# A change to a kernel

A Trainium2 kernel in raw Bass. Each change is traced through the code before it is run; then its result is given, and at the end why.

## The inputs

From the reference program:

~~~python
D_MODEL = 1024
BATCH = 1
SEQ = 256
DEPTH = 2
GRID_W = 64
CTX_LEN = 256
N_HEADS = 8
N_KV_HEADS = 2
HEAD_DIM = 64
GROUP = N_HEADS // N_KV_HEADS
WINDOW = 128
BLOCK = 128
ROPE_BASE = 10000.0
ROPE_FREQS = HEAD_DIM // 4
CONF_W = 256
CONF_K = 31
SC_W = 256
SC_K = 3
FN_W = 256
FN_GROUPS = 4
FN_GROUP_W = FN_W // FN_GROUPS
N_BRANCH = 4
Q_W = N_HEADS * HEAD_DIM
KV_W = N_KV_HEADS * HEAD_DIM
IN_SIZES = (Q_W, KV_W, KV_W, 2 * CONF_W, SC_W, SC_W, SC_W, FN_W, N_BRANCH * D_MODEL)
IN_W = Q_W + 2 * KV_W + 2 * CONF_W + 3 * SC_W + FN_W + N_BRANCH * D_MODEL
D_FF = 2816
FFN_K = 3
EPS = 1e-6
NEG_INF = -1e30
kernel_name = "hybrid_parallel_mixer_dit_block"
_drawn_inputs = setup_inputs
def setup_inputs(seed: int = 0) -> dict:
    key = jax.random.key(seed)
    ks = jax.random.split(key, 25)
    D = D_MODEL
    def nrm(k, shape, s):
        return jax.random.normal(k, shape, jnp.float32) * s
    return {
        "x": nrm(ks[0], (BATCH, SEQ, D), 1.0),
        "c": nrm(ks[1], (BATCH, D), 1.0),
        "ctx": nrm(ks[2], (BATCH, CTX_LEN, D), 1.0),
        "c_ctx": nrm(ks[3], (D,), 1.0),
        "w_ada": nrm(ks[4], (DEPTH, D, 6 * D), 0.5 * D ** -0.5),
        "b_ada": nrm(ks[5], (DEPTH, 6 * D), 0.02),
        "g_mix": 1.0 + nrm(ks[6], (DEPTH, D), 0.02),
        "w_in": nrm(ks[7], (DEPTH, D, IN_W), D ** -0.5),
        "attn_sink": nrm(ks[8], (DEPTH, N_HEADS), 1.0),
        "conf_dw_w": nrm(ks[9], (DEPTH, CONF_K, CONF_W), CONF_K ** -0.5),
        "conf_dw_b": nrm(ks[10], (DEPTH, CONF_W), 0.02),
        "conf_ln_g": 1.0 + nrm(ks[11], (DEPTH, CONF_W), 0.02),
        "conf_ln_b": nrm(ks[12], (DEPTH, CONF_W), 0.02),
        "sc_w": nrm(ks[13], (DEPTH, SC_K, SC_W), SC_K ** -0.5),
        "w_br_attn": nrm(ks[14], (DEPTH, Q_W, D), Q_W ** -0.5),
        "w_br_conf": nrm(ks[15], (DEPTH, CONF_W, D), CONF_W ** -0.5),
        "w_br_sconv": nrm(ks[16], (DEPTH, SC_W, D), SC_W ** -0.5),
        "w_br_fourier": nrm(ks[17], (DEPTH, FN_W, D), FN_W ** -0.5),
        "w_out": nrm(ks[18], (DEPTH, D, D), D ** -0.5),
        "g_ffn": 1.0 + nrm(ks[19], (DEPTH, D), 0.02),
        "w_up": nrm(ks[20], (DEPTH, D, 2 * D_FF), D ** -0.5),
        "ffn_dw_w": nrm(ks[21], (DEPTH, FFN_K, D_FF), FFN_K ** -0.5),
        "ffn_dw_b": nrm(ks[22], (DEPTH, D_FF), 0.02),
        "w_down": nrm(ks[23], (DEPTH, D_FF, D), D_FF ** -0.5),
        "g_final": 1.0 + nrm(ks[24], (D,), 0.02),
    }
def setup_inputs(seed=0):
    import zlib
    import numpy as np
    out = dict(_drawn_inputs(seed))
    spreads = {}
    factors = {'ctx': 3.307,
     'g_mix': 4.827,
     'attn_sink': 8.0,
     'conf_dw_b': 64.0,
     'conf_ln_g': 200.0,
     'conf_ln_b': 200.0,
     'g_ffn': 20.199,
     'ffn_dw_b': 29.533,
     'g_final': 23.077}
    for name, (base, spread) in spreads.items():
        noise = np.random.default_rng([zlib.crc32(name.encode()), seed]).standard_normal(out[name].shape)
        drawn = base * np.exp(spread * noise) if base else spread * noise
        out[name] = __import__('jax').numpy.asarray(drawn.astype(out[name].dtype))
    for name, factor in factors.items():
        out[name] = (out[name] * factor).astype(out[name].dtype)
    return out
~~~

## The kernel

This version passes the check below. Parts that the changes do not touch are left out, as marked.

~~~python
from contextlib import ExitStack
import concourse.bass as bass
from concourse import mybir
F32 = mybir.dt.float32
F32R = mybir.dt.float32r
ALU = mybir.AluOpType
ACT = mybir.ActivationFunctionType
AX = mybir.AxisListType
P = 128
D = 1024
DEPTH = 2
SEQ = 256
CTX = 256
KD = D // P
# ... lines 15 to 17 left out
CONF_W, CONF_K = 256, 31
SC_W, SC_K = 256, 3
FN_W = 256
D_FF = 2816
HALF_FF = D_FF // 2 // P
EPS = 1e-6
NT = SEQ + CTX
PAD = (CONF_K - 1) // 2
SLOTS = 4
AHEAD = 3
TAPS = 2 * CONF_K
ADA_A, ADA_B = 16, 32
ADA_L = ADA_A + ADA_B
PHASES = [("in", 18, 8), ("fn", 8, 10), ("sc", 8, 10), ("at", 12, 8), ("cf", 8, 10), ("out", 8, 8),
          ("up0", 22, 8), ("dn0", 8, HALF_FF), ("up1", 22, 8), ("dn1", 8, HALF_FF)]
START, SIZE, LEN = {}, [], {}
for _name, _count, _tiles in PHASES:
    START[_name] = len(SIZE)
    LEN[_name] = _count
# ... lines 37 to 58 stand in the diff
MAT, _at = {}, 0
for _name, _n in [("ident", 128), ("mean", 128), ("rot", 128), ("mask0", 128), ("mask1", 128),
# ... lines 61 to 63 left out
NMAT = _at
class Step:
    def __init__(self, n, idx, i=None):
        self.n, self.idx, self.i = n, idx, i
        self.slot = n % SLOTS
    def up(self, base, per=4):
        return base if self.i is None else base + per * self.i
    def filled(self, item, ahead=0):
        p = PLACE[(item, self.n + ahead)]
        per = 0 if self.i is None else (PLACE[(item, self.n + ahead + SLOTS)] - p) * 16 // SLOTS
        return p % SLOTS, self.up(16 * (p // SLOTS + 1), per)
def walk(eng, layer, name, step, lead=0, skip=0, keep=0):
    first, count = layer * PER_LAYER + START[name], LEN[name]
    if lead:
        skip = max(skip, -(-lead // SLOTS))
# ... lines 79 to 85 stand in the diff
            for j in range(SLOTS):
                step(Step(first + j, j, i))
        lead = 0
    for idx in range(max(lead, groups * SLOTS), count):
        step(Step(first + idx, idx))
def program(nc, io):
    ctx = ExitStack()
    with ctx:
# ... lines 94 to 97 left out
        def place(name, shape, dt=F32):
            size = 4
            for s in shape:
                size *= s
            offset = top[0]
            top[0] += -(-size // 32) * 32
            return at(name, shape, dt, offset)
        SLOT = HALF_FF * P
# ... lines 106 to 111 stand in the diff
        h_lo = place("h_lo", [KD, NT], F32R)
        y_off = top[0]
        y_hi = place("y_hi", [8, NT], F32R)
        y_lo = place("y_lo", [8, NT], F32R)
        yc_hi = place("yc_hi", [2, NT], F32R)
        yc_lo = place("yc_lo", [2, NT], F32R)
# ... lines 118 to 121 left out
        glu = place("glu", [2, 2, SEQ + 2 * PAD])
        acc = place("acc", [2, NT])
# ... lines 124 to 126 left out
        sqb = place("sqb", [NT])
        sqa = place("sqa", [NT])
        mat = place("mat", [NMAT])
        vec = place("vec", [NVEC])
        csil = place("csil", [KD, 2])
        mod = place("mod", [2, ADA_L, 2])
        gsc = place("gsc", [2, 2, KD])
# ... lines 134 to 150 left out
        psA = [ctx.enter_context(nc.psum_tensor(f"psA{b}", [P, 512], F32)) for b in range(4)]
        psB = [ctx.enter_context(nc.psum_tensor(f"psB{b}", [P, 512], F32)) for b in range(4)]
        def sem(name):
            return ctx.enter_context(nc.semaphore(name))
        raw_full = [sem(f"raw_full{s}") for s in range(SLOTS)]
        mats_in, vecs_in, x_full, x_again, stored = map(sem, ("mats_in", "vecs_in", "x_full", "x_again", "stored"))
# ... lines 157 to 162 stand in the diff
        pads, rot, rope, fc_mm, fc, fn_mm, fn_head, fn_rest = map(sem, (
            "pads", "rot", "rope", "fc_mm", "fc", "fn_mm", "fn_head", "fn_rest"))
        sc_step, sc_head, sc_rest, sigd = map(sem, ("sc_step", "sc_head", "sc_rest", "sigd"))
        s_mm, negm, expd, den, pn, t_mm, pt, o_mm, o_head, o_rest = map(sem, (
            "s_mm", "negm", "expd", "den", "pn", "t_mm", "pt", "o_mm", "o_head", "o_rest"))
        tap, ln_mean, ln_xc, ln_sq, ln_var, ln_root, ln_inv, ln_n, ln_silu, ln_head, ln_rest = map(sem, (
            "tap", "ln_mean", "ln_xc", "ln_sq", "ln_var", "ln_root", "ln_inv", "ln_n", "ln_silu", "ln_head",
            "ln_rest"))
        prod, m_sum, m_head, m_rest = map(sem, ("prod", "m_sum", "m_head", "m_rest"))
# ... lines 172 to 174 left out
        def V(name, i):
            return vec[:, VEC[name] + i:VEC[name] + i + 1]
        def Vd(name, i):
            return vec[:, bass.ds(VEC[name] + i, 1)]
        def streams(layer):
            return 2 if layer == 0 else 1
        def both(ap, T):
            return ap.rearrange("p (s t) -> p s t", s=T // SEQ)
# ... lines 183 to 194 left out
        U0 = [0, NU[0]]
        block = ctx.enter_context(nc.Block())
# ... lines 197 to 274 stand in the diff
                sp.dma_start(io["out"][:, kk, :], y_out[:, kk, :]).then_inc(stored, 16)
            sp.wait_ge(stored, 16 * KD)
        @block.gpsimd
# ... lines 278 to 283 stand in the diff
                w0 = w_hi[:, st.slot, tile * P:(tile + 1) * P]
                w1 = w_lo[:, st.slot, tile * P:(tile + 1) * P]
                pe.matmul(out, w0, hi, start=first, stop=False)
                pe.matmul(out, w0, lo, start=False, stop=False)
                return pe.matmul(out, w1, hi, start=False, stop=last)
            def begin(st):
                pe.wait_ge(rest_done, st.up(st.n + 1))
                if st.n >= SLOTS:
                    pe.wait_ge(evac, st.up(st.n - SLOTS + 1))
            def from_h(st, T, out):
# ... lines 294 to 309 stand in the diff
                for st in sts:
                    begin(st)
                for kk in range(count):
                    pe.wait_ge(ready[0], ready[1] + kk + 1)
                    for st in sts:
                        mm = product(psA[st.slot][:, 0:T], st, kk, hi[:, kk, 0:T], lo[:, kk, 0:T],
                                     kk == 0, kk == count - 1)
                        if kk == count - 1:
                            mm.then_inc(chunk_done, 1)
            def norm_stat(layer, which, T):
                pe.wait_ge(sq_sum, 7 * (2 * layer + which + 1))
# ... lines 321 to 334 stand in the diff
                    begin(st)
                    if idx == 5:
                        for tb in range(NT // P):
# ... lines 338 to 378 left out
                for j in range(len(un) + 2):
# ... lines 380 to 393 left out
                    if j >= 2:
# ... lines 395 to 400 left out
                        for b in range(nk):
                            mm = pe.matmul(psB[pair % 2][64 * half:64 * half + 64, 0:P],
# ... lines 403 to 410 stand in the diff
                        pe.wait_ge(pn, u0 + j)
                        if j >= 3:
                            pe.wait_ge(pt, u0 + j - 2)
                        for b in range(nk):
# ... lines 415 to 425 stand in the diff
                        mm = product(psB[st.slot][:, 0:T], st, KD + c, hi[:, c, 0:T], lo[:, c, 0:T],
                                     c == 0, c == tiles - 1)
# ... lines 428 to 445 stand in the diff
                        if idx == 11:
                            pe.wait_ge(ln_root, layer + 1)
                        for half, ps in enumerate((psA, psB)):
                            for c in range(4):
                                mm = product(ps[st.slot][:, 0:T], st, 4 * half + c, y_hi[:, 4 + c, 0:T],
                                             y_lo[:, 4 + c, 0:T], c == 0, c == 3)
                    mm.then_inc(chunk_done, 1)
                    if idx == 6:
                        pe.wait_ge(ln_sq, 2 * layer + 2)
                        pe.wait_ge(evac, m0)
                        for c, sq in enumerate((sqb, sqa)):
# ... lines 457 to 463 stand in the diff
                        mm = product(psA[st.slot][:, 0:T], st, kk, mg_hi[:, kk, 0:T], mg_lo[:, kk, 0:T],
                                     kk == 0, kk == KD - 1)
                    mm.then_inc(chunk_done, 1)
                lead(layer, "out", T, KD, mg_hi, mg_lo, (m_rest, 8 * layer))
# ... lines 468 to 503 stand in the diff
        def _(act):
            def head(st, tiles):
# ... lines 506 to 508 left out
                act.wait_ge(raw_full[r], full)
                if st.n >= 1:
                    act.wait_ge(chunk_done, st.up(st.n))
# ... lines 512 to 522 left out
            def norm(layer, which, T):
# ... lines 524 to 526 left out
                act.activation(sqb[:, 0:T], psB[0][:, 0:T], ACT.Sqrt, bias=V("eps", 0)).then_inc(root, 1)
                for kk in range(KD):
                    act.wait_ge(ht, 8 * r + kk + 1)
                    for s in range(T // SEQ):
                        cols = slice(s * SEQ, (s + 1) * SEQ)
# ... lines 532 to 537 stand in the diff
            act.wait_ge(x_full, 64)
# ... lines 539 to 542 left out
            for layer in range(DEPTH):
                n0 = layer * PER_LAYER
# ... lines 545 to 673 left out
        def _(dve):
            def rest(st, tiles):
# ... lines 676 to 679 left out
                dve.wait_ge(head_done, st.up(st.n + AHEAD + 1))
                dve.tensor_tensor(w_lo[:, s, 0:tiles * P], raw[:, r, 0:tiles * P],
# ... lines 682 to 701 stand in the diff
                    dve.wait_ge(sq_done, count + 1)
                    if o > 1:
                        dve.wait_ge(sq_sum, 7 * r + o - 1)
                    dve.tensor_tensor(sqa[:, 0:T], sqa[:, 0:T], sqb[:, 0:T], ALU.add).then_inc(sq_sum, 1)
            def norm(layer, which, T):
                r = 2 * layer + which
# ... lines 708 to 714 stand in the diff
                            dve.wait_ge(h_rest, 8 * r + kk - 1)
# ... lines 716 to 731 left out
            dve.tensor_scalar(nsink[:, :], vec[:, VEC["sink"]:VEC["sink"] + DEPTH * N_HEADS], -1.0, None, ALU.mult)\
# ... lines 733 to 747 stand in the diff
                    dve.memset(cx[:, :, :, :], 0.0).then_inc(pads, 1)
                    dve.memset(glu[:, :, :, :], 0.0).then_inc(pads, 1)
                    dve.wait_ge(pads, 4)
                for idx in range(LEN["in"]):
                    st = Step(n0 + idx, idx)
                    rest(st, size(st, "in"))
                    ps = psA[st.slot]
# ... lines 755 to 811 left out
                for c in range(2):
# ... lines 813 to 830 stand in the diff
                        s, qi, t, half = un[j]
# ... lines 832 to 837 left out
                        dve.tensor_scalar(small[:, j % 2, 1:2], small[:, j % 2, 0:1], -HEAD ** -0.5,
                                          nsink[:, h:h + 1], ALU.mult, ALU.min).then_inc(negm, 1)
                    if 1 <= j <= len(un):
# ... lines 841 to 847 left out
                        dve.wait_ge(den, 2 * (u0 + j))
# ... lines 849 to 855 stand in the diff
                        pair = (j - 4) // 2
                        s, qi, t, _ = un[2 * pair]
                        c0 = SEQ * s + P * qi
# ... lines 859 to 866 stand in the diff
                        return X[:, st_o, c0:c0 + T]
                    return X[:, bass.ds(st_o, 1), c0:c0 + T].rearrange("p a t -> p (a t)")
                def branch(name, b):
                    def step(st):
# ... lines 871 to 874 left out
                        dve.wait_ge(sigd, st.up(34 * layer + 2 + 8 * b + st.idx + 1))
                        dve.wait_ge(chunk_done, st.up(st.n + 1))
                        ps, sg = psB[st.slot][:, 0:T], sig[st.n % 2][:, 0:T]
                        if b == 0:
                            dve.tensor_tensor(dyn_sum(o), ps, sg, ALU.mult).then_inc(evac, 1)
                        else:
                            g = 8 * (b - 1) + st.idx
                            if g >= 2:
                                dve.wait_ge(m_sum, st.up(24 * layer + g - (st.idx > 0)))
                            t = tmp[st.n % 2][:, 0:T]
# ... lines 885 to 890 stand in the diff
                    dve.tensor_tensor(mg_lo[:, o, 0:T], branch_sum(layer, o), mg_hi[:, o, 0:T].bitcast(F32),
# ... lines 892 to 895 left out
                for idx in range(LEN["at"]):
# ... lines 897 to 903 left out
                    if idx % 3 == 2:
                        for half, ps in enumerate((psA, psB)):
# ... lines 906 to 911 left out
                            dve.tensor_tensor(t, ps[st.slot][:, 0:T], sig[half][:, 0:T], ALU.mult)\
                                .then_inc(*((evac, 3) if half else (prod, 1)))
                        for half in range(2):
                            o = idx // 3 * 2 + half
                            if half == 0:
                                dve.wait_ge(prod, 4 * layer + idx // 3 + 1)
# ... lines 918 to 923 stand in the diff
                        dve.wait_ge(ln_inv, layer + 1)
# ... lines 925 to 935 left out
                def residual(name, which, r, ada_col):
                    def step(st):
# ... lines 938 to 942 left out
                        for s in range(S):
                            cols = slice(s * SEQ, (s + 1) * SEQ)
                            old = x_in if layer == 0 and name == "out" else X
                            if st.i is None:
                                dst, src = X[:, st.idx, cols], old[:, st.idx, cols]
                                g = mod[:, layer, ada_col + st.idx, s:s + 1]
                            else:
                                dst = X[:, bass.ds(o, 1), cols].rearrange("p a t -> p (a t)")
                                src = dst
# ... lines 952 to 957 stand in the diff
                for idx in range(LEN["out"]):
                    residual("out", 1, 2 * layer + 1, 16)(Step(n0 + START["out"] + idx, idx))
                add_square(8 * (2 * layer + 1) + 7, T)
                norm(layer, 1, T)
                for f in range(2):
                    p0 = HALF_FF * (2 * layer + f)
                    def hidden_rest(st, pair, b):
                        dve.wait_ge(hid_head, st.up(p0 + pair + 1, 2))
# ... lines 966 to 968 left out
                    def lift(st):
# ... lines 970 to 975 left out
                        if st.idx % 2 == 0:
# ... lines 977 to 979 left out
                            dve.tensor_scalar(t3, p3, Vd("ffn_w", st.up(w + 1, 6)), None, ALU.mult).then_inc(cv, 1)
                            dve.wait_ge(cv, st.up(c0 + 1, 4))
                            dve.scalar_tensor_tensor(t3[:, :, 1:SEQ], p3[:, :, 0:SEQ - 1], Vd("ffn_w", st.up(w, 6)),
                                                     t3[:, :, 1:SEQ], ALU.mult, ALU.add).then_inc(cv, 1)
                            dve.wait_ge(cv, st.up(c0 + 2, 4))
                            dve.scalar_tensor_tensor(t3[:, :, 0:SEQ - 1], p3[:, :, 1:SEQ],
                                                     Vd("ffn_w", st.up(w + 2, 6)), t3[:, :, 0:SEQ - 1],
                                                     ALU.mult, ALU.add).then_inc(evac, 1)
# ... lines 988 to 994 stand in the diff
                        walk(dve, layer, name, residual(name, 1, None, 40), keep=AHEAD)
# ... lines 996 to 999 left out
            dve.wait_ge(root, 2 * DEPTH + 1)
            dve.reciprocal(sqb[:, 0:SEQ], sqb[:, 0:SEQ]).then_inc(inv, 1)
            dve.wait_ge(inv, 2 * DEPTH + 1)
# ... lines 1003 to 1042 left out
def kernel(**inputs):
# ... lines 1044 to 1047 left out
    def tiles(w):
        kk, mm = w.shape
        return w.reshape(kk // P, P, mm // P, P).transpose(2, 0, 1, 3)
    def chunks(t):
        n, c = t.shape[:2]
        return np.ascontiguousarray(t.transpose(0, 2, 1, 3).reshape(n, P, c * P))
    def channels(x):
        return x.T.reshape(-1, P, x.shape[0]).transpose(1, 0, 2)
    arrays = {"mat": constants()}
    heads = np.concatenate([np.arange(HEAD) + HEAD * h for t in range(4) for h in (t, t + 4)])
    arrays["x"] = np.ascontiguousarray(np.concatenate([channels(a["x"][0]), channels(a["ctx"][0])], axis=2))
    vec = np.zeros((P, NVEC), np.float32)
# ... lines 1060 to 1070 left out
    put("ln_b", a["conf_ln_b"].reshape(-1, P).T)
    put("sc_w", a["sc_w"].reshape(DEPTH, SC_K, 2, P).transpose(3, 0, 2, 1).reshape(P, -1))
# ... lines 1073 to 1080 stand in the diff
        wq, wk, wv, wcf, wb, wc, wx, wf = (tiles(w[:, s:e]) for s, e in zip(at[:-1], at[1:]))
        wq = tiles(w[:, heads])
# ... lines 1083 to 1094 left out
        up = tiles(a["w_up"][layer]).reshape(2, 2, HALF_FF, KD, P, P)
# ... lines 1096 to 1100 left out
    io = {name: nc.dram_tensor(name, x.shape, F32, kind="ExternalInput").ap() for name, x in arrays.items()}
# ... lines 1102 to 1105 left out
~~~

## The check

Each version is built for the chip and then run in the instruction-level simulator with its race detector on. The run must end, and the outputs must be finite and agree with the reference within bounds. A version can fail by a data race, a semaphore race, a deadlock, NaN or inf, wrong values, a read of memory that it has not written, or a refusal by the build. The simulator fills memory that was never written with NaN and refuses most reads of bytes that still belong to an earlier tile.

## Change 1, to the kernel above

~~~diff
--- before.py
+++ after.py
@@ -37,22 +37,45 @@
     SIZE += [_tiles] * _count
 PER_LAYER = len(SIZE)
 TOTAL = DEPTH * PER_LAYER
-ADA_AT, _a = {}, ADA_A
-for _n, _count in ([(START["in"] + LEN["in"] - 1, ADA_B)] + [(START["up0"] + _m, 1) for _m in range(20)]
-                   + [(START["up1"] + _m, 1) for _m in range(20)] + [(START["dn1"] + _m, 1) for _m in range(8)]):
-    ADA_AT[_n] = list(range(_a, _a + _count))
-    _a += _count
+ADA_AT, REDUCE, _a = {}, {}, ADA_A
+for _first, _count in ((START["fn"], ADA_B), (START["up0"], 16), (START["dn0"], 8), (START["up1"], 16),
+                       (START["dn1"], 8)):
+    for _m in range(_count):
+        ADA_AT[_first + _m] = _a
+        _a += 1
 assert _a == DEPTH * ADA_L
-FILLS = [("ada", _a) for _a in range(ADA_A)]
+for _g, _n in enumerate((START["sc"], START["at"] + 1, START["at"] + 9, START["cf"] + 4, START["up0"] + 8,
+                         START["up0"] + 16, START["up1"], START["up1"] + 8, START["up1"] + 16, PER_LAYER)):
+    REDUCE[_n] = 2 + _g
+ADA_PE = (5, 6, 7)
+ADA_FIRST = [8 * _g + _k for _g in range(2) for _k in (0, 5, 1, 6, 2, 7, 3, 4)]
+FILLS = [("ada", _a) for _a in ADA_FIRST]
 for _n in range(TOTAL):
     FILLS.append(("w", _n))
-    FILLS += [("ada", _a) for _a in ADA_AT.get(_n - AHEAD, [])]
+    if _n - AHEAD in ADA_AT:
+        FILLS.append(("ada", ADA_AT[_n - AHEAD]))
 PLACE = {_f: _p for _p, _f in enumerate(FILLS)}
+ADA_COUNT, _dve, _pe = {}, 0, 0
+for _kind, _a in FILLS:
+    if _kind == "ada":
+        if _a < ADA_A and _a % 8 in ADA_PE:
+            _pe += 1
+            ADA_COUNT[_a] = _pe
+        else:
+            _dve += 1
+            ADA_COUNT[_a] = _dve
+def ada_vectors(a):
+    return 2 if a < ADA_L or a % ADA_L < 16 else 1
+ADA_STEPS, _s = {}, 0
+for _kind, _a in FILLS:
+    if _kind == "ada" and not (_a < ADA_A and _a % 8 in ADA_PE):
+        _s += ada_vectors(_a)
+        ADA_STEPS[_a] = _s
 VEC, _at = {}, 0
 for _name, _n in [("cc", 2 * KD), ("b_ada", DEPTH * ADA_L), ("g_mix", DEPTH * KD), ("g_ffn", DEPTH * KD),
                   ("g_final", KD), ("sink", DEPTH * N_HEADS), ("conf_w", DEPTH * TAPS), ("conf_b", DEPTH * 2),
                   ("ln_g", DEPTH * 2), ("ln_b", DEPTH * 2), ("sc_w", DEPTH * 2 * SC_K),
-                  ("ffn_w", DEPTH * 2 * HALF_FF * 3), ("ffn_b", DEPTH * 2 * HALF_FF), ("eps", 1)]:
+                  ("ffn_w", DEPTH * 2 * HALF_FF * 3), ("ffn_b", DEPTH * 2 * HALF_FF), ("eps", 1), ("one", 1)]:
     VEC[_name] = _at
     _at += _n
 NVEC = _at
@@ -79,7 +102,7 @@
     groups = (count - keep) // SLOTS
     if groups - skip < 2:
         skip = groups = 0
-    for idx in range(lead, skip * SLOTS):
+    for idx in range(lead, min(skip * SLOTS, count)):
         step(Step(first + idx, idx))
     if groups:
         with eng.Fori(skip, groups) as i:
@@ -106,6 +129,7 @@
         raw = place("raw", [SLOTS, SLOT])
         w_hi = place("w_hi", [SLOTS, SLOT], F32R)
         w_lo = place("w_lo", [SLOTS, SLOT], F32R)
+        ada_sum = place("ada_sum", [2, KD * P])
         X = place("X", [KD, NT])
         h_off = top[0]
         h_hi = place("h_hi", [KD, NT], F32R)
@@ -157,6 +181,8 @@
         head_done, rest_done = sem("head_done"), sem("rest_done")
         chunk_done, ada_done = sem("chunk_done"), sem("ada_done")
         evac = sem("evac")
+        ada_pe, ada_acc, reduced = sem("ada_pe"), sem("ada_acc"), sem("ada_reduced")
+        tap_pool = sem("tap_pool")
         csil_done, nsink_done, mod_done, gsc_done = map(sem, ("csil_done", "nsink_done", "mod_done", "gsc_done"))
         sq_done, sq_sum, stat, root, inv, ht, h_head, h_rest = map(sem, (
             "sq_done", "sq_sum", "stat", "root", "inv", "ht", "h_head", "h_rest"))
@@ -197,78 +223,40 @@
         @block.sync
         def _(sp):
             sp.dma_start(vec[:, :], io["vec"]).then_inc(vecs_in, 16)
-            for kk in range(4):
-                sp.dma_start(X[:, 2 * kk:2 * kk + 2, :], io["x"][:, 2 * kk:2 * kk + 2, :]).then_inc(x_full, 16)
-            sp.dma_start(mat[:, :], io["mat"]).then_inc(mats_in, 16)
             def slot_free(p, shift=0):
                 if p >= SLOTS:
                     item, m = FILLS[p - SLOTS]
-                    sp.wait_ge(rest_done if item == "w" else ada_done, m + 1 + shift)
-            def load_ada(a, i=None):
+                    if item == "w":
+                        sp.wait_ge(rest_done, m + 1 + shift)
+                    elif m < ADA_A and m % 8 in ADA_PE:
+                        sp.wait_ge(ada_pe, ADA_COUNT[m])
+                    else:
+                        sp.wait_ge(ada_done, ADA_COUNT[m])
+            def load_ada(a):
                 p = PLACE[("ada", a)]
-                slot_free(p, 0 if i is None else SLOTS * i)
-                dst = raw[:, p % SLOTS, 0:KD * P]
-                if i is None:
-                    sp.dma_start(dst, io["w_ada"][a]).then_inc(raw_full[p % SLOTS], 16)
-                else:
-                    sp.dma_start(dst, io["w_ada"][bass.ds(a + SLOTS * i, 1)].rearrange("a p n -> p (a n)"))\
-                        .then_inc(raw_full[p % SLOTS], 16)
-            for a in range(ADA_A):
+                slot_free(p)
+                sp.dma_start(raw[:, p % SLOTS, 0:KD * P], io["w_ada"][a]).then_inc(raw_full[p % SLOTS], 16)
+            for a in ADA_FIRST:
                 load_ada(a)
             for layer in range(DEPTH):
                 for name, _, tiles in PHASES:
                     src = io[f"w_{name}{layer}"]
-                    mixed = layer == 0 and name in ("up0", "up1")
                     def load(st):
                         p = PLACE[("w", st.n)]
                         slot_free(p, 0 if st.i is None else SLOTS * st.i)
                         dst = raw[:, p % SLOTS, 0:tiles * P]
                         if st.i is None:
                             sp.dma_start(dst, src[st.idx]).then_inc(raw_full[p % SLOTS], 16)
-                            behind = ADA_AT.get(st.n - AHEAD, [])
-                            if len(behind) > 1:
-                                for a in behind[:SLOTS]:
-                                    load_ada(a)
-                                with sp.Fori(1, len(behind) // SLOTS) as i:
-                                    for a in behind[:SLOTS]:
-                                        p = PLACE[("ada", a)]
-                                        sp.wait_ge(ada_done, a + 1 + SLOTS * (i - 1))
-                                        sp.dma_start(raw[:, p % SLOTS, 0:KD * P],
-                                                     io["w_ada"][bass.ds(a + SLOTS * i, 1)]
-                                                     .rearrange("a p n -> p (a n)")).then_inc(raw_full[p % SLOTS], 16)
-                            else:
-                                for a in behind:
-                                    load_ada(a)
+                            if st.n - AHEAD in ADA_AT:
+                                load_ada(ADA_AT[st.n - AHEAD])
                         else:
                             sp.dma_start(dst, src[bass.ds(st.up(st.idx), 1)].rearrange("a p n -> p (a n)"))\
                                 .then_inc(raw_full[p % SLOTS], 16)
-                    def load_mixed(st):
-                        if st.i is None:
-                            return load(st)
-                        n = st.n + 2 * SLOTS
-                        for item, m in (("w", n), FILLS[PLACE[("w", n)] + 1]):
-                            p = PLACE[(item, m)]
-                            was, used = FILLS[p - SLOTS]
-                            assert was == item
-                            sp.wait_ge(rest_done if item == "w" else ada_done,
-                                       used + 1 - 2 * SLOTS + SLOTS * st.i)
-                            if item == "w":
-                                dst, at_ = raw[:, p % SLOTS, 0:tiles * P], st.up(st.idx)
-                                rows = src[bass.ds(at_, 1)]
-                            else:
-                                dst, at_ = raw[:, p % SLOTS, 0:KD * P], m - 2 * SLOTS + SLOTS * st.i
-                                rows = io["w_ada"][bass.ds(at_, 1)]
-                            sp.dma_start(dst, rows.rearrange("a p n -> p (a n)")).then_inc(raw_full[p % SLOTS], 16)
-                    if mixed:
-                        walk(sp, layer, name, load_mixed, skip=2)
-                    elif layer == 0 and name in ("in", "fn", "dn0", "dn1") or layer == 1 and name == "in":
-                        for idx in range(LEN[name]):
-                            load(Step(layer * PER_LAYER + START[name] + idx, idx))
-                    else:
-                        walk(sp, layer, name, load)
+                    walk(sp, layer, name, load, skip=LEN[name] if layer == 0 or name == "in" else 0)
                     if layer == 0 and name == "cf":
                         sp.wait_ge(chunk_done, START["fn"] + 1)
-                        sp.wait_ge(tap, TAPS)
+                        sp.wait_ge(tap, CONF_K)
+                        sp.wait_ge(tap_pool, 2 * CONF_K)
                         sp.dma_start(x_in[:, :, :], io["x"]).then_inc(x_again, 16)
             for kk in range(KD):
                 sp.wait_ge(fin, kk + 1)
@@ -278,6 +266,22 @@
         def _(pool):
             pool.memset(glu[:, :, :, :], 0.0).then_inc(pads, 1)
             pool.memset(cx[:, :, :, :], 0.0).then_inc(pads, 1)
+            for layer in range(DEPTH):
+                S = streams(layer)
+                part, dst = both(sqb[:, 0:SEQ * S], SEQ * S), both(acc[:, 1, 0:SEQ * S], SEQ * S)
+                c0 = 2 * CONF_K * layer
+                pool.wait_ge(evac, layer * PER_LAYER + LEN["in"])
+                for j in range(CONF_K):
+                    w = V("conf_w", TAPS * layer + CONF_K + j)
+                    src = glu[:, 1, 0:S, j:j + SEQ]
+                    if j == 0:
+                        pool.tensor_scalar(dst, src, w, V("conf_b", 2 * layer + 1), ALU.mult, ALU.add)\
+                            .then_inc(tap_pool, 2)
+                        continue
+                    pool.wait_ge(tap_pool, c0 + 2 * j)
+                    pool.tensor_scalar(part, src, w, 0.0, ALU.mult, ALU.add).then_inc(tap_pool, 1)
+                    pool.wait_ge(tap_pool, c0 + 2 * j + 1)
+                    pool.tensor_tensor(dst, dst, part, ALU.add).then_inc(tap_pool, 1)
         @block.tensor
         def _(pe):
             def product(out, st, tile, hi, lo, first, last):
@@ -294,16 +298,29 @@
                 for kk in range(KD):
                     mm = product(out, st, kk, h_hi[:, kk, 0:T], h_lo[:, kk, 0:T], kk == 0, kk == KD - 1)
                 return mm
-            def ada(a, i=None):
+            def ada_product(a, first):
                 p = PLACE[("ada", a)]
-                per = 0 if i is None else PLACE[("ada", a + SLOTS)] - p
-                pe.wait_ge(raw_full[p % SLOTS], 16 * (p // SLOTS + 1) + (0 if i is None else 16 * per // SLOTS * i))
-                col = 2 * (a % ADA_L)
-                out = psB[3][:, col:col + 2] if i is None else psB[3][:, bass.ds(col + 2 * SLOTS * i, 2)]
-                for kk in range(KD):
-                    mm = pe.matmul(out, raw[:, p % SLOTS, kk * P:(kk + 1) * P],
-                                   csil[:, kk, :], start=(kk == 0), stop=(kk == KD - 1))
-                mm.then_inc(ada_done, 1)
+                pe.wait_ge(raw_full[p % SLOTS], 16 * (p // SLOTS + 1))
+                for c in range(KD):
+                    col = 2 * (a // 8 * KD + c)
+                    mm = pe.matmul(psB[3][:, col:col + 2], raw[:, p % SLOTS, c * P:(c + 1) * P],
+                                   csil[:, a % 8, :], start=(first and c == 0), stop=False, skip_group_check=True)
+                mm.then_inc(ada_pe, 1)
+            def reduce_group(g, bank, onto):
+                pe.wait_ge(ada_acc, ADA_STEPS[8 * g + 7 if g > 1 else 8 * g + 4])
+                for c in range(KD):
+                    for vv in range(ada_vectors(8 * g)):
+                        col = 2 * c + vv + (2 * KD * g if onto else 0)
+                        mm = pe.matmul(bank[:, col:col + 1], ada_sum[:, vv, c * P:(c + 1) * P], V("one", 0),
+                                       start=not onto, stop=True, skip_group_check=onto)
+                mm.then_inc(reduced, 1)
+            def reduce_in_front(st):
+                if st.i is None and st.n in REDUCE:
+                    pe.wait_ge(evac, st.n - SLOTS + 1)
+                    reduce_group(REDUCE[st.n], psB[st.slot], False)
+            def reduction_read(st):
+                if st.i is None and st.n in REDUCE:
+                    pe.wait_ge(mod_done, REDUCE[st.n] + 1)
             def lead(layer, name, T, count, hi, lo, ready):
                 first = layer * PER_LAYER + START[name]
                 sts = [Step(first + j, j) for j in range(AHEAD)]
@@ -321,14 +338,19 @@
                 pe.matmul(psB[0][:, 0:T], M("mean"), sqa[:, 0:T], start=True, stop=True).then_inc(stat, 1)
             pe.wait_ge(csil_done, 1)
             pe.wait_ge(mats_in, 16)
-            norm_stat(0, 0, NT)
-            for a in range(ADA_A):
-                ada(a)
+            for g in range(2):
+                for a in ADA_FIRST[8 * g:8 * g + 8]:
+                    if a % 8 in ADA_PE:
+                        ada_product(a, a == ADA_PE[0])
+                if g == 0:
+                    norm_stat(0, 0, NT)
+                reduce_group(g, psB[3], True)
             for layer in range(DEPTH):
                 n0 = layer * PER_LAYER
                 T = SEQ * streams(layer)
                 if layer:
                     norm_stat(layer, 0, NT)
+                    reduce_group(REDUCE[PER_LAYER], psB[1], False)
                 lead(layer, "in", T, KD, h_hi, h_lo, (h_rest, 16 * layer))
                 for idx in range(AHEAD, LEN["in"]):
                     st = Step(n0 + idx, idx)
@@ -403,8 +425,6 @@
                                            v[:, k0 + b, 64 * half:64 * half + 64],
                                            probT[:, j % 2, b * P:(b + 1) * P], start=(b == 0), stop=(b == nk - 1))
                         mm.then_inc(o_mm, 1)
-                    if layer == 0 and j < ADA_B:
-                        ada(ADA_A + j)
                     if 1 <= j <= len(un):
                         s = un[j - 1][0]
                         nk = 4 if s == 0 else 2
@@ -415,11 +435,12 @@
                             mm = pe.transpose(psA[2 + (j - 1) % 2][:, b * P:(b + 1) * P],
                                               prob[:, (j - 1) % 2, b * P:(b + 1) * P], M("ident"))
                         mm.then_inc(t_mm, 1)
-                pe.wait_ge(mod_done, 4 + 2 * layer)
                 pe.wait_ge(o_rest, (u0 + len(un)) // 2)
                 def merge(st, hi, lo, tiles, wait):
+                    reduce_in_front(st)
                     begin(st)
                     from_h(st, T, psA[st.slot][:, 0:T])
+                    reduction_read(st)
                     if wait is not None:
                         pe.wait_ge(*wait)
                     for c in range(tiles):
@@ -428,18 +449,21 @@
                     mm.then_inc(chunk_done, 1)
                 walk(pe, layer, "fn", lambda st: merge(st, y_hi[:, 0:2, :], y_lo[:, 0:2, :], 2, None))
                 walk(pe, layer, "sc", lambda st: merge(st, y_hi[:, 2:4, :], y_lo[:, 2:4, :], 2,
-                                                       (sc_rest, 2 * layer + 2)))
+                                                       (sc_rest, 2 * layer + 2)), skip=1 - layer)
                 m0 = n0 + START["at"]
                 pe.wait_ge(evac, m0 - 3)
-                pe.wait_ge(tap, TAPS * (layer + 1))
+                pe.wait_ge(tap, CONF_K * (layer + 1))
+                pe.wait_ge(tap_pool, 2 * CONF_K * (layer + 1))
                 for c in range(2):
                     mm = pe.matmul(psB[m0 % 4][:, 0:T], M("mean"), acc[:, c, 0:T], start=(c == 0), stop=(c == 1))
                 mm.then_inc(ln_mean, 1)
                 for idx in range(LEN["at"]):
                     st = Step(m0 + idx, idx)
+                    reduce_in_front(st)
                     begin(st)
                     if idx % 3 < 2:
                         mm = from_h(st, T, psA[st.slot][:, 0:T])
+                        reduction_read(st)
                     else:
                         if idx == 8:
                             pe.wait_ge(ln_xc, 2 * layer + 2)
@@ -457,7 +481,8 @@
                             mm = pe.matmul(psB[(m0 + 3) % 4][:, 0:T], M("mean"), sq[:, 0:T],
                                            start=(c == 0), stop=(c == 1))
                         mm.then_inc(ln_var, 1)
-                walk(pe, layer, "cf", lambda st: merge(st, yc_hi, yc_lo, 2, (ln_rest, 2 * layer + 2)))
+                walk(pe, layer, "cf", lambda st: merge(st, yc_hi, yc_lo, 2, (ln_rest, 2 * layer + 2)),
+                     skip=2 * (1 - layer))
                 def project(st):
                     begin(st)
                     for kk in range(KD):
@@ -468,36 +493,26 @@
                 walk(pe, layer, "out", project, lead=AHEAD)
                 norm_stat(layer, 1, T)
                 for f in range(2):
-                    mixed = layer == 0
-                    a0 = ADA_AT[START[f"up{f}"]][0]
                     def lift(st):
+                        reduce_in_front(st)
                         begin(st)
                         from_h(st, T, psA[st.slot][:, 0:T]).then_inc(chunk_done, 1)
-                        if mixed and st.idx < 20:
-                            ada(a0 + st.idx, st.i)
+                        reduction_read(st)
+                    straight = LEN["up0"] if layer == 0 else 0
                     if f == 0:
                         lead(layer, "up0", T, KD, h_hi, h_lo, (h_rest, 8 * (2 * layer + 1)))
-                        if mixed:
-                            for idx in range(AHEAD):
-                                ada(a0 + idx)
-                        walk(pe, layer, "up0", lift, lead=AHEAD)
+                        walk(pe, layer, "up0", lift, lead=AHEAD, skip=straight)
                     else:
-                        walk(pe, layer, "up1", lift, skip=1)
+                        walk(pe, layer, "up1", lift, skip=straight)
                     def lower(st):
                         begin(st)
                         for c in range(HALF_FF):
                             mm = product(psA[st.slot][:, 0:T], st, c, hid_hi[:, c, 0:T], hid_lo[:, c, 0:T],
                                          c == 0, c == HALF_FF - 1)
                         mm.then_inc(chunk_done, 1)
-                        for a in ADA_AT.get(st.n, []):
-                            ada(a)
                     name = f"dn{f}"
                     lead(layer, name, T, HALF_FF, hid_hi, hid_lo, (hid_rest, HALF_FF * (2 * layer + f)))
-                    for idx in range(AHEAD):
-                        for a in ADA_AT.get(n0 + START[name] + idx, []):
-                            ada(a)
-                    for idx in range(AHEAD, LEN[name]):
-                        lower(Step(n0 + START[name] + idx, idx))
+                    walk(pe, layer, name, lower, lead=AHEAD)
             pe.wait_ge(sq_sum, 7 * (2 * DEPTH + 1))
             pe.matmul(psB[0][:, 0:SEQ], M("mean"), sqa[:, 0:SEQ], start=True, stop=True).then_inc(stat, 1)
         @block.scalar
@@ -532,6 +547,9 @@
                         op = act.activation(h_hi[:, kk, cols], tmp[kk % 2][:, cols], ACT.Identity,
                                             bias=mod[:, layer, 24 * which + kk, s:s + 1])
                     op.then_inc(h_head, 1)
+            for kk in range(4):
+                act.dma_start(X[:, 2 * kk:2 * kk + 2, :], io["x"][:, 2 * kk:2 * kk + 2, :]).then_inc(x_full, 16)
+            act.dma_start(mat[:, :], io["mat"]).then_inc(mats_in, 16)
             act.wait_ge(vecs_in, 16)
             act.activation(csil[:, :, :].rearrange("p k c -> p (k c)"), vec[:, VEC["cc"]:VEC["cc"] + 2 * KD],
                            ACT.Silu).then_inc(csil_done, 1)
@@ -682,20 +700,47 @@
                                   w_hi[:, s, 0:tiles * P].bitcast(F32), ALU.subtract).then_inc(rest_done, 1)
             def size(st, name):
                 return SIZE[START[name]] if st.i is not None else SIZE[(st.n + AHEAD) % PER_LAYER]
-            def read_mod(layer, c0, count, done, norms):
-                dve.wait_ge(ada_done, ADA_L * layer + c0 + count)
-                bank = psB[3][:, 2 * c0:2 * (c0 + count)].rearrange("p (c v) -> p c v", v=2)
-                b = VEC["b_ada"] + ADA_L * layer + c0
-                for vv in range(2):
-                    dve.tensor_tensor(mod[:, layer, c0:c0 + count, vv], bank[:, :, vv], vec[:, b:b + count],
-                                      ALU.add).then_inc(mod_done, 1)
-                dve.wait_ge(mod_done, 2 * done + 2)
-                for which in norms:
-                    g = VEC["g_mix" if which == 0 else "g_ffn"] + KD * layer
+            def ada_step(a):
+                p, g, kk = PLACE[("ada", a)], a // 8, a % 8
+                dve.wait_ge(raw_full[p % SLOTS], 16 * (p // SLOTS + 1))
+                if kk == 0 and g >= 1:
+                    dve.wait_ge(reduced, g)
+                done = ADA_STEPS[a] - ada_vectors(a)
+                if kk and done:
+                    dve.wait_ge(ada_acc, done)
+                for vv in range(ada_vectors(a)):
+                    w, dst, c = raw[:, p % SLOTS, 0:KD * P], ada_sum[:, vv, :], csil[:, kk, vv:vv + 1]
+                    if kk == 0:
+                        op = dve.tensor_scalar(dst, w, c, None, ALU.mult)
+                    else:
+                        op = dve.scalar_tensor_tensor(dst, w, c, dst, ALU.mult, ALU.add)
+                    op.then_inc(ada_acc, 1)
+                dve.wait_ge(ada_acc, ADA_STEPS[a])
+                dve.engine_nop().then_inc(ada_done, 1)
+            def read_mod(g, bank):
+                dve.wait_ge(reduced, g + 1)
+                layer, c0 = g // 6, KD * (g % 6)
+                b = VEC["b_ada"] + KD * g
+                vs = ada_vectors(8 * g)
+                ps = bank[:, 0:2 * KD].rearrange("p (c v) -> p v c", v=2)[:, 0:vs, :]
+                for vv in range(vs):
+                    op = dve.tensor_tensor(mod[:, layer, c0:c0 + KD, vv], ps[:, vv, :], vec[:, b:b + KD], ALU.add)
+                op.then_inc(mod_done, 1)
+                if g % 6 in (1, 4):
+                    dve.wait_ge(mod_done, g + 1)
+                    which = g % 6 // 3
+                    gv = VEC["g_mix" if which == 0 else "g_ffn"] + KD * layer
                     for vv in range(2):
-                        dve.scalar_tensor_tensor(gsc[:, which, vv, :],
-                                                 mod[:, layer, 24 * which + 8:24 * which + 16, vv],
-                                                 1.0, vec[:, g:g + KD], ALU.add, ALU.mult).then_inc(gsc_done, 1)
+                        if vv < vs:
+                            op = dve.scalar_tensor_tensor(gsc[:, which, vv, :], mod[:, layer, c0:c0 + KD, vv],
+                                                          1.0, vec[:, gv:gv + KD], ALU.add, ALU.mult)
+                    op.then_inc(gsc_done, 1)
+            def ada_behind(st):
+                if st.i is None:
+                    if st.n + 1 in REDUCE and st.n + 1 < PER_LAYER:
+                        read_mod(REDUCE[st.n + 1], psB[(st.n + 1) % SLOTS])
+                    if st.n in ADA_AT:
+                        ada_step(ADA_AT[st.n])
             def add_square(count, T):
                 r, o = divmod(count, 8)
                 if o:
@@ -708,7 +753,7 @@
                 dve.wait_ge(root, r + 1)
                 dve.reciprocal(sqb[:, 0:T], sqb[:, 0:T]).then_inc(inv, 1)
                 dve.wait_ge(inv, r + 1)
-                dve.wait_ge(gsc_done, 2 * r + 2 if layer == 0 else 8)
+                dve.wait_ge(gsc_done, r + 1)
                 for kk in range(KD + 1):
                     if kk < KD:
                         if kk >= 2:
@@ -733,15 +778,20 @@
                 .then_inc(nsink_done, 1)
             for kk in range(KD):
                 add_square(kk, NT)
+            dve.wait_ge(csil_done, 1)
+            for a in ADA_FIRST:
+                if a % 8 not in ADA_PE:
+                    ada_step(a)
+            for g in range(2):
+                read_mod(g, psB[3][:, 2 * KD * g:2 * KD * (g + 1)])
             for ahead in range(AHEAD):
                 rest(Step(ahead - AHEAD, 0), 8)
-            read_mod(0, 0, ADA_A, 0, [0])
             for layer in range(DEPTH):
                 n0 = layer * PER_LAYER
                 S = streams(layer)
                 T = SEQ * S
                 if layer:
-                    read_mod(1, 0, ADA_L, 2, [0, 1])
+                    read_mod(REDUCE[PER_LAYER], psB[1])
                 norm(layer, 0, NT)
                 dve.wait_ge(pads, 2)
                 if layer:
@@ -813,18 +863,17 @@
                     dve.wait_ge(sc_head, 2 * layer + c + 1)
                     dve.tensor_tensor(y_lo[:, 2 + c, 0:T], pc[:, c, 0:T], y_hi[:, 2 + c, 0:T].bitcast(F32),
                                       ALU.subtract).then_inc(sc_rest, 1)
-                def conv_tap(i):
-                    j, c = divmod(i, 2)
-                    w = V("conf_w", TAPS * layer + CONF_K * c + j)
-                    src, dst = glu[:, c, 0:S, j:j + SEQ], both(acc[:, c, 0:T], T)
+                def conv_tap(j):
+                    w = V("conf_w", TAPS * layer + j)
+                    src, dst = glu[:, 0, 0:S, j:j + SEQ], both(acc[:, 0, 0:T], T)
                     if j == 0:
-                        op = dve.tensor_scalar(dst, src, w, V("conf_b", 2 * layer + c), ALU.mult, ALU.add)
+                        op = dve.tensor_scalar(dst, src, w, V("conf_b", 2 * layer), ALU.mult, ALU.add)
                     else:
-                        dve.wait_ge(tap, TAPS * layer + i - 1)
+                        dve.wait_ge(tap, CONF_K * layer + j)
                         op = dve.scalar_tensor_tensor(dst, src, w, dst, ALU.mult, ALU.add)
                     op.then_inc(tap, 1)
                 un, u0 = units(layer), U0[layer]
-                per = -(-TAPS // len(un))
+                per = -(-CONF_K // len(un))
                 todo = 0
                 for j in range(len(un) + 4):
                     if j < len(un):
@@ -849,7 +898,7 @@
                         dve.tensor_scalar(prob[:, b, 0:width], prob[:, b, 0:width], small[:, b, 4:5], None,
                                           ALU.mult).then_inc(pn, 1)
                     for _ in range(per):
-                        if todo < TAPS:
+                        if todo < CONF_K:
                             conv_tap(todo)
                             todo += 1
                     if j >= 4 and j % 2 == 0:
@@ -859,8 +908,6 @@
                         dve.wait_ge(o_head, u0 // 2 + pair + 1)
                         dve.tensor_tensor(y_lo[:, 4 + t, c0:c0 + P], psB[pair % 2][:, 0:P],
                                           y_hi[:, 4 + t, c0:c0 + P].bitcast(F32), ALU.subtract).then_inc(o_rest, 1)
-                if layer == 0:
-                    read_mod(0, ADA_A, ADA_B, 1, [1])
                 def dyn_sum(st_o):
                     c0 = 0 if layer == 0 else SEQ
                     if isinstance(st_o, int):
@@ -885,6 +932,8 @@
                             dve.tensor_tensor(t, ps, sg, ALU.mult).then_inc(evac, 1)
                             dve.wait_ge(evac, st.up(st.n + 1))
                             dve.tensor_tensor(dyn_sum(o), dyn_sum(o), t, ALU.add).then_inc(m_sum, 1)
+                        if layer == 0:
+                            ada_behind(st)
                     return step
                 def merged_rest(o):
                     dve.wait_ge(m_head, 8 * layer + o + 1)
@@ -918,6 +967,8 @@
                             else:
                                 dve.wait_ge(evac, st.n + 1)
                             dve.tensor_tensor(dyn_sum(o), dyn_sum(o), tmp[half][:, 0:T], ALU.add).then_inc(m_sum, 1)
+                    if layer == 0:
+                        ada_behind(st)
                     if idx == 8:
                         dve.wait_ge(ln_root, layer + 1)
                         dve.reciprocal(sqb[:, 0:T], sqb[:, 0:T]).then_inc(ln_inv, 1)
@@ -952,6 +1003,8 @@
                                 g = mod[:, layer, bass.ds(o + ada_col, 1), s:s + 1].rearrange("p a b -> p (a b)")
                             op = dve.scalar_tensor_tensor(dst, psA[st.slot][:, cols], g, src, ALU.mult, ALU.add)
                         op.then_inc(evac, 1)
+                        if layer == 0:
+                            ada_behind(st)
                     return step
                 if layer == 0:
                     dve.wait_ge(x_again, 16)
@@ -988,7 +1041,9 @@
                         else:
                             dve.wait_ge(silu, st.up(p0 + pair + 1, 2))
                             dve.tensor_tensor(sig[b][:, 0:T], ps, tmp[b][:, 0:T], ALU.mult).then_inc(evac, 1)
-                    walk(dve, layer, f"up{f}", lift, skip=1, keep=AHEAD)
+                        if layer == 0:
+                            ada_behind(st)
+                    walk(dve, layer, f"up{f}", lift, skip=1 if layer else LEN["up0"], keep=AHEAD)
                     hidden_rest(Step(0, 0), HALF_FF - 1, (HALF_FF - 1) % 2)
                     name = f"dn{f}"
                     if f == 0:
@@ -1073,8 +1128,10 @@
     put("ffn_w", a["ffn_dw_w"].reshape(DEPTH, 3, 2 * HALF_FF, P).transpose(3, 0, 2, 1).reshape(P, -1))
     put("ffn_b", a["ffn_dw_b"].reshape(-1, P).T)
     vec[:, VEC["eps"]] = EPS
+    vec[:, VEC["one"]] = 1.0
     arrays["vec"] = vec
-    arrays["w_ada"] = np.concatenate([chunks(tiles(w)) for w in a["w_ada"]])
+    arrays["w_ada"] = np.ascontiguousarray(a["w_ada"].reshape(DEPTH, KD, P, 6, D).transpose(0, 3, 1, 2, 4)
+                                           .reshape(-1, P, D))
     for layer in range(DEPTH):
         w = a["w_in"][layer]
         at = np.cumsum([0, Q_W, KV_W, KV_W, 2 * CONF_W, SC_W, SC_W, SC_W, FN_W])
~~~

### Trace

**Step 1. The diff in order.**
- Tables: `ADA_AT` becomes one item per step, and `REDUCE`, `ADA_FIRST`, `ADA_COUNT`, `ADA_STEPS` and a `vec` column "one" are new.
- `walk`: the straight part is bounded by `count`.
- New buffer `ada_sum` [2, 1024], about 8 KiB per partition. New semaphores `ada_pe`, `ada_acc`, `reduced`, `tap_pool`.
- SP: the loads of `X` and `mat` leave; `slot_free` picks among three semaphores; layer 0 runs straight; the `x_in` load waits for both tap counts.
- Pool: 31 taps of channel group 1 into `acc[:, 1]`, scratch in `sqb`.
- PE: `ada_product` and `reduce_group` replace `ada`. Reductions go into `psB[3]` at the start, later into `psB[st.slot]`, the last into `psB[1]`.
- ACT: issues the `X` and `mat` loads.
- DVE: `ada_step`, `read_mod(g, bank)`, `ada_behind`; its taps cover group 0 only; `gsc_done` counts once per norm.
- Host: `w_ada` is laid out as [layer, group, kk, p, D].

**Step 2. Layout and indices.** `transpose(0, 3, 1, 2, 4)` gives a = 8·(6·layer + group) + kk. Thus `a // 8` is the group (0 to 11) and `a % 8` the contraction tile. `raw[p, c*P:(c+1)*P]` with `csil[:, a % 8, :]` contracts the right rows. On DVE the partial products stay per partition, and the matmul against `V("one", 0)` sums over partitions. "one" is written by the host with `vec`. The arithmetic agrees.

**Step 3. Accumulation in `psB[3]`.** Are the written bits right? Only a = 5, c = 0 has start, which clears the whole bank's bits. Products 6 and 7 then add on group 0's columns. Item 13 finds columns 16 to 31 clear and overwrites. The reductions with `start=not onto` (False) add. By the Trainium skill's PSUM page a clear bit overwrites and a set bit adds, so the sums are complete.

**Step 4. Bank sharing at startup.** After its last startup step (a = 12), DVE runs `read_mod(0, psB[3][:, 0:16])`, which waits only for `reduced` ≥ 1. That held already before `ada_step(8)`. PE meanwhile waits for `ADA_STEPS[12]`, the same last step, and then writes columns 16 to 31 of `psB[3]`. Does anything order that read against those writes? `read_mod(0)` waits for 1, not 2, and PE does not wait for `mod_done` there. The byte ranges are disjoint, but the bank and quadrants are the same. The Trainium skill's PSUM page says two engines in one bank and quadrant at once collide, whatever the columns. This is an open hazard that depends on timing.

**Step 5. Pool taps.** The first tap adds 2. Tap j waits for c0 + 2j, writes `part`, waits for one more, then adds. The total is 2 + 30·2 = 62 = `2 * CONF_K`, which is what PE and SP await. Each read of `part` follows a completion wait. All operands are SBUF. The Pool start waits for `evac` at the end of "in"; the norm's use of `sqb` precedes that. PE's `ln_mean` waits for both tap counts, ahead of the later `sqb` use. Left-out lines might use `sqb` in between; nothing printed does.

**Step 6. Fill order.** Does DVE consume in the order SP fills? SP loads w n, then `ADA_AT[n - 3]`. DVE at step n handles w n + 3 in `rest`, then item `ADA_AT[n]`. The orders match. `ada_done` rises once per DVE item and `ADA_COUNT` counts along `FILLS`, so `slot_free` waits for attainable values.

**Step 7. Reduction of group 2.** The starts are: in 0, fn 18, sc 26, at 34, cf 46, out 54, up0 62, dn0 84, up1 92, dn1 114, end 122. `ADA_AT[18 + m] = 16 + m`, so steps 18 to 25 carry a = 16 to 23. In particular `ADA_AT[25] = 23`, the last member of group 2. `REDUCE[26] = 2`.

PE at step 26 runs `reduce_in_front`: `evac` ≥ 23, then `pe.wait_ge(ada_acc, ADA_STEPS[...])` with index 8·2 + 7 = 23. Only afterwards does it raise `reduced` to 3.

DVE at step 25 calls `ada_behind`. First `st.n + 1 in REDUCE`: 26 is there and below 122, so `read_mod(2, psB[2])` comes first, with `dve.wait_ge(reduced, g + 1)`, that is 3. Only after it comes `ada_step(ADA_AT[25])`, that is `ada_step(23)`.

Could `reduced` be 3 already? Startup gives 2 from groups 0 and 1. The next increment on PE is the group 2 reduction, so no.

Could `ada_acc` reach `ADA_STEPS[23]` otherwise? Its only increment is in `ada_step`, and that count includes item 23's own two operations. Item 22, done at step 24, leaves it two short.

So DVE waits for PE's reduction while PE waits for an instruction behind DVE's wait in the same queue. That is a cycle.

**Step 8. Could DVE avoid this path?** `ada_behind` acts only when `st.i is None`, and the call that walks "fn" on DVE is left out. If straight, step 7 holds. If it ran as a hardware loop, `ada_step(16..23)` would not be issued there, and PE's wait at step 26 would still go unmet. Either way the run stops.

**Step 9. Other groups.** Group 3 ends at step 33 and is read at step 34; group 4 ends at 41 and is read at 42. Those close. Group 5 ends at 49 and is read at 49 (`cf + 4` = 50); group 6 ends at 69 and is read at 69. These repeat the inversion.

**Step 10. Remaining places.** `gsc_done` rises at groups 1, 4, 7 and 10, which fits `r + 1`. `tap` now counts 31 per layer on DVE and in each printed wait. `ACT` raises `x_full` four times by 16, matching its 64.

**Step 11. Weighing.** The cycle between DVE's wait for `reduced` 3 and PE's wait for item 23 holds on every schedule, in layer 0 between "fn" and "sc". The shared `psB[3]` in step 4 lies earlier in time but depends on overlap. The forecast is a run that never ends, with the bank conflict as the lesser alternative.

Verdict before the run: it deadlocks (chance of passing: 3 in 100).

### Result

The version failed with a data race.

~~~text
PsumBankConflict: PSUM bank conflict (core 0): DVE READ(psB3) and the earlier PE WRITE(psB3) both use PSUM bank 7, partitions 0-31, and nothing orders them: the earlier instruction is PE instruction #65 and engine DVE is only synchronized with PE instructions through #57.
Prior Instruction I-1337 :  PE Matmult out=[dt.float32@psB3_set+30:[[512, 128], [1, 2]]] in=[dt.float32@csil_71_set+14:[[16, 128], [1, 2]], dt.float32@raw_49_set+2304:[[5632, 128], [1, 128]]] start_tensor_calc=False stop_tensor_calc=False tile_size=(128, 128) tile_position=(0, 0)  update:S[ada_pe]++1
Current Instruction I-10157 : DVE TensorTensor wait:S[ada_reduced]>=1 out=[dt.float32@mod_72_set:[[192, 128], [2, 8]]] in=[dt.float32@psB3_set:[[512, 128], [2, 8]], dt.float32@vec_70_set+16:[[494, 128], [1, 8]]] op=AluOpType.add 
~~~

## Trying a fix

Step 4 found this unordered `psB[3]` read. The message pins PE #65, ending item 15's product at columns 30 and 31; DVE waits only for `S[ada_reduced]>=1`, synchronized through #57. Wait for 2 first. Steps 7 and 9 found the hidden cycle; finish `ada_step` before `read_mod`.

~~~diff
--- before.py
+++ after.py
@@ -738,8 +738,8 @@
             def ada_behind(st):
                 if st.i is None:
+                    if st.n in ADA_AT:
+                        ada_step(ADA_AT[st.n])
                     if st.n + 1 in REDUCE and st.n + 1 < PER_LAYER:
                         read_mod(REDUCE[st.n + 1], psB[(st.n + 1) % SLOTS])
-                    if st.n in ADA_AT:
-                        ada_step(ADA_AT[st.n])
             def add_square(count, T):
                 r, o = divmod(count, 8)
@@ -783,4 +783,5 @@
                 if a % 8 not in ADA_PE:
                     ada_step(a)
+            dve.wait_ge(reduced, 2)
             for g in range(2):
                 read_mod(g, psB[3][:, 2 * KD * g:2 * KD * (g + 1)])
~~~

`reduced` reaches 2 after all startup writes to `psB[3]`, and PE needs nothing behind that wait. After the swap, item 23 precedes the wait for group 2. At steps 34 and 42 `ada_step` starts a new group, but its wait equals the one `read_mod` makes, and its predecessor group is complete. The remaining risk is left-out code: Pool's scratch in `sqb`, and DVE walks that must run straight in layer 0. A pass is likelier than not. Chance of passing: 77 in 100.

The patched version passed the check.

The pass confirms that `dve.wait_ge(reduced, 2)` orders the startup read; the patched version was not run on a chip. It cures the fault, and gives up the overlap of group 0's read with group 1's writes; a separate bank for group 1 would keep it. The check ran both hunks together, so it does not prove the swap alone, which rests on the trace of steps 7 and 9.

## Why change 1 failed

Nothing orders group 0's read against the last PE writes of group 1, and here the two need an order, since the message and the Trainium skill's PSUM page both judge by bank and quadrant, not by column. Before the change, `dve.wait_ge(ada_done, ADA_L * layer + c0 + count)` awaited all 16 products. A chip would be exposed as well: the final `ada_acc` count releases the reductions just as DVE reaches the read.

The trace in hindsight. Step 4 found the unordered pair of engines but left it "an open hazard that depends on timing", and step 11 ranked it below the later deadlock. The checker asks whether a wait orders the two, and the missing wait is fixed in the code. The step also named only the reductions. Tracing the refills would have shown that DVE learns of item 14, whose slot 3 item 12 refills, but not of item 15 in slot 1.

The cycle of step 7 follows from the printed lines if DVE walks "fn" straight. That call is left out, but the patched version could not have passed otherwise, since items 16 to 23 would not have been issued. The cycle lies behind the startup and was not reached by the failing run. The patched version does not have it, since it calls `ada_step(ADA_AT[st.n])` first. Step 9 stopped early: groups 7 to 10 show the same inversion, at steps 77, 91, 99 and 107, and the one swap in `ada_behind` mends them too.

To carry over. When several groups share one PSUM bank and another engine reads a finished group, check that a wait orders the read against every write into that bank and quadrant, the write before the read or the read before the write, even where the columns are disjoint. A missing order at startup is met before a certain deadlock further on.
